# A change to a kernel

A Trainium2 kernel in raw Bass. Each change is traced through the code before it is run; then its result is given, and at the end why.

## The inputs

From the reference program:

~~~python
D_MODEL = 1024
BATCH = 1
SEQ = 1024
DEPTH = 2
N_MIXERS = 2
N_LRU_LAYERS = (DEPTH + N_MIXERS - 1) // N_MIXERS
N_RWKV_LAYERS = DEPTH // N_MIXERS
D_RNN = 1280
LRU_BLOCKS = 10
LRU_BLOCK = D_RNN // LRU_BLOCKS
CONV_WIDTH = 4
LRU_C = 8.0
LRU_MIN_RAD = 0.9
LRU_MAX_RAD = 0.999
RW_HEAD = 64
RW_HEADS = D_MODEL // RW_HEAD
LORA_DECAY = 64
LORA_AAA = 64
LORA_MV = 32
LORA_GATE = 160
N_SHIFT_MIX = 6
RW_GN_EPS = 64e-5
D_FF = ((8 * D_MODEL // 3 + 255) // 256) * 256
D_PLE = 256
RMS_EPS = 1e-6
_first_inputs = first_inputs
_narrow_inputs = first_inputs
DEPTH_2 = 1
CONV_WIDTH_2 = D_MODEL
CONV_SIZE = 31
SSM_WIDTH = D_MODEL // 2
SSM_GROUP = 16
SSM_GROUPS = SSM_WIDTH // SSM_GROUP
SSM_STATE = 64
DT_MIN = 0.001
DT_MAX = 0.1
LN_EPS = 1e-5
IN_SPLITS = (2 * CONV_WIDTH_2, CONV_WIDTH_2, SSM_WIDTH, SSM_WIDTH, D_MODEL, D_MODEL)
IN_WIDTH = sum(IN_SPLITS)
IN_OFFSETS = [int(v) for v in np.cumsum(IN_SPLITS)[:-1]]
_drawn_inputs = setup_inputs
def setup_inputs(seed=0):
    out = dict(first_inputs(seed))
    for name, value in second_inputs(seed + 1).items():
        if name != "x":
            out[name + "_2"] = value
    return out
def setup_inputs(seed=0):
    import zlib
    import numpy as np
    out = dict(_drawn_inputs(seed))
    spreads = {}
    factors = {'conv_b_2': 5.302,
     'conv_ln_gain_2': 3.648,
     'conv_ln_bias_2': 8.0,
     'ssm_lambda_re_2': 64.0,
     'ssm_lambda_im_2': 40.872,
     'ssm_log_dt_2': 44.208,
     'ssm_b_re_2': 57.296,
     'ssm_b_im_2': 58.672,
     'ssm_c_re_2': 58.928,
     'ssm_c_im_2': 56.64,
     'b_ssm_glu_2': 61.1,
     'post_norm_gain_2': 3.592}
    for name, (base, spread) in spreads.items():
        noise = np.random.default_rng([zlib.crc32(name.encode()), seed]).standard_normal(out[name].shape)
        drawn = base * np.exp(spread * noise) if base else spread * noise
        out[name] = jnp.asarray(drawn.astype(out[name].dtype))
    for name, factor in factors.items():
        out[name] = (out[name] * factor).astype(out[name].dtype)
    return out
~~~

## The kernel

This version passes the check below. Parts that the changes do not touch are left out, as marked.

~~~python
import numpy as np
import concourse.bass as bass
from concourse import mybir
from contextlib import ExitStack
P = 128
T = 1024
HALF = 512
D = 1024
DT = D // P
RNN = 1280
RT = RNN // P
FF = 2816
# ... lines 13 to 21 left out
CHUNK = 64
HEAD = 64
# ... lines 24 to 48 left out
    def at(self, n):
        return self.base + n
# ... lines 51 to 59 left out
def build(nc, A, out, stop=None, start=None):
# ... lines 61 to 64 left out
    with ctx:
# ... lines 66 to 93 left out
            def at(self, name, shape, dt, kib):
                return nc.alloc_sbuf_tensor_at(name, shape, dt, offset=self.base + int(kib * 1024))
# ... lines 96 to 119 left out
        pc = sb("rw_pc", [P, DT, T // CHUNK])
# ... lines 121 to 126 left out
        def after(name, n):
            s = sig(name)
            return s.sem, s.at(n)
        def tick(name, by=1):
            return sig(name).sem, by
# ... lines 132 to 145 left out
        class Flow:
# ... lines 147 to 193 left out
            def hi(self, act, upto):
                while self.next_hi <= min(upto, len(self.strips) - 1):
# ... lines 196 to 201 left out
                    act.activation(self.slot(whi, n), self.raw[n], ACT.Copy).then_inc(*tick("w_hi"))
# ... lines 203 to 213 left out
            def half(self, turn, h):
                return ps[self.bank_of[turn]][:, h, :]
# ... lines 216 to 219 left out
            def out(self, turn):
                return tick(f"ps_out_{self.bank_of[turn]}")
# ... lines 222 to 407 left out
        class FastOperand:
# ... lines 409 to 427 left out
            def high(self, act, i, j):
                act.wait_ge(*{0: after("n_raw", j + 1), 1: after("n_raw", 2 * j + 5), 4: after("n_raw", 2 * j + 6),
                              2: after("n_t", j + 1), 3: after("n_t", 2 * j + 6)}[i])
                act.activation(self.hx[i][:, j, :], self.lr[i][:, j, :], ACT.Copy).then_inc(*tick("n_hi"))
            def high_whole(self, act, i):
                act.wait_ge(*after("n_t", 16 if i == 6 else 20))
                act.activation(self.hx[i][:, :, :], self.lr[i][:, :, :], ACT.Copy).then_inc(*tick("n_hi"))
# ... lines 435 to 500 left out
        class LateOperand(FastOperand):
# ... lines 502 to 507 left out
            def high(self, act, i, j):
                act.wait_ge(*{0: after("n_raw", j + 1), 1: after("n_raw", j + 5), 2: after("n_t", j + 1)}[i])
                act.activation(self.hx[i][:, j, :], self.lr[i][:, j, :], ACT.Copy).then_inc(*tick("n_hi"))
            def high_whole(self, act, i):
                act.wait_ge(*(after("n_raw", 12) if i == 4 else after("n_t", {5: 8, 3: 12, 6: 16}[i])))
                act.activation(self.hx[i][:, :, :], self.lr[i][:, :, :], ACT.Copy).then_inc(*tick("n_hi"))
# ... lines 514 to 548 left out
        class FastFeed:
# ... lines 550 to 585 left out
            def emit(self, block, tail, ahead=3):
                W, X, Z, fast, lr = self.W, self.X, self.Z, self.fast, self.lr
# ... lines 588 to 590 left out
                e, s, hx, lx, units = fast.e, fast.s, fast.hx, fast.lx, fast.units
# ... lines 592 to 652 left out
                def _(act):
# ... lines 654 to 665 left out
                    def high(v, i):
                        act.wait_ge(*after(f"x7_in_{i}", 16 * v))
                        act.activation(part(hx, v, i), part(lr, v, i), ACT.Copy).then_inc(*tick("x7_hi"))
                    X.kept_first(act)
                    for q in range(count):
# ... lines 671 to 710 left out
                        if last:
                            act.wait_ge(*after("q_efree", count - inner))
                            Z.high(act, 4)
                            Z.high(act, 5)
# ... lines 715 to 720 left out
                    Z.high(act, 6)
                    Z.high(act, 7)
                    for m in range(2, DT):
                        Z.square(act, m)
                    act.wait_ge(*after("p_in", 16))
                    act.activation(ph, p, ACT.Copy).then_inc(*tick("p_hi"))
                    W.hi(act, at_proj[1])
                    Z.scalar_norm(act)
# ... lines 729 to 743 left out
                def _(dve):
                    def wide(h):
                        return X.rms[:, h * HALF:(h + 1) * HALF].unsqueeze(1).to_broadcast([P, 2, HALF])
# ... lines 747 to 804 left out
                    def low(v, i):
                        dve.wait_ge(*after("x7_hi", 7 * (v - 1) + i + 1))
                        dve.tensor_tensor(part(lx, v, i), part(lr, v, i), part(hx, v, i).bitcast(fp32), ALU.subtract)\
                           .then_inc(*tick("x7_lo"))
                    X.late(dve, fast)
                    for q in range(count):
# ... lines 811 to 826 left out
                        if not more:
                            dve.wait_ge(*after("w_mm", units[q][2] + 1))
                            Z.low(dve, 0)
                            Z.low(dve, 1)
                            Z.sum(dve, 1)
# ... lines 832 to 844 left out
                        if not more:
                            Z.low(dve, 2)
                            Z.low(dve, 3)
# ... lines 848 to 855 left out
                    for m in range(4, DT):
                        Z.low(dve, m)
                    for m in range(2, DT):
                        Z.sum(dve, m)
                    Z.vector_norm(dve)
                    for m in range(DT):
# ... lines 862 to 866 left out
                        Z.scaled(dve, t, at_gate[m]).then_inc(*W.out(W.turn_of[at_gate[m]]))
# ... lines 868 to 919 left out
        PAIRS = T // (2 * CHUNK)
        QD = dram("rw_arbkv", [PAIRS, P, DT, 5, 2 * CHUNK])
        def by_pair(m, j):
            return QD[:, :, m, j, :].rearrange("c p t -> p c t")
        def in_pairs(x):
            return x.rearrange("p (c t) -> p c t", t=2 * CHUNK)
# ... lines 926 to 933 left out
        class SsmPrepare:
            def __init__(self, W, over_h, at, va, cq, spare):
# ... lines 936 to 947 left out
                self.v = {n: over_h(f"sp_{n}", [P, SQ], fp32, 6 + 16 * f * k) for k, n in enumerate(
# ... lines 949 to 996 left out
            def states_out_of(self, act, c):
# ... lines 998 to 1001 left out
                act.activation(self.two[:, :, :].rearrange("p z n -> p (z n)"), W.flat(turn), ACT.Copy).then_inc(*W.out(turn))
# ... lines 1003 to 1020 left out
            def on_vector(self, dve):
# ... lines 1022 to 1072 left out
                def inputs():
                    def wideh(t):
                        return t.unsqueeze(2).to_broadcast([P, SQ, SSM_H])
# ... lines 1076 to 1098 left out
                def states_in(c):
# ... lines 1100 to 1104 left out
                    pr, pi = (pv[:, z, at, :].unsqueeze(3).to_broadcast(dims) for z in range(2))
                    br, bi = (bb[:, z, at, :].unsqueeze(2).to_broadcast(dims) for z in range(2))
                    cmul(self.va[:, 0, :, :, :], self.va[:, 1, :, :, :], pr, pi, br, bi, t, t)
                    dve.engine_nop().then_inc(*tick("sp_va"))
                def states_out(c):
# ... lines 1110 to 1115 left out
                    pr, pi = (pw[:, z, at, :].unsqueeze(3).to_broadcast(dims) for z in range(2))
                    cr, ci = (bc[:, 2 + z, at, :].unsqueeze(2).to_broadcast(dims) for z in range(2))
# ... lines 1118 to 1123 left out
                def feed(c):
# ... lines 1125 to 1127 left out
                    mul(self.dg[:, :, :], const[0:SSM_H, 0, 0:SSM_H].unsqueeze(1).to_broadcast(dims),
                        self.dd[:, 8 * c:8 * c + 8].unsqueeze(2).to_broadcast(dims))
# ... lines 1130 to 1138 left out
                def turn_table():
                    ch(dve.memset(rot[:, 0, :, 0:1], 1.0))
                    ch(dve.memset(rot[:, 1, :, 0:1], 0.0))
                    for i in range(7):
                        m = 1 << i
                        r = self.tmp[:, 0:SQ * m].rearrange("p (q c) -> p q c", q=SQ)
                        wr, wi = (rp[:, 3 + i, z, :].unsqueeze(2).to_broadcast([P, SQ, m]) for z in range(2))
# ... lines 1146 to 1175 left out
        GATE_AT = (0, 1, 2, 3) + tuple(4 + j for j in GATE_OVER)
        KEPT = [f"op_out_{n}_{z}" for n in ("rr", "ks", "aa", "ab", "vv") for z in range(2)]
        KEPT += ["scan_in_a", "scan_in_b", "sc_const"]
        for name in KEPT:
            sig(name)
# ... lines 1181 to 1187 stand in the diff
                self.level = at("sc_level", [P, 5, CHUNK], fp32, 184.75)
                self.first = at("sc_first", [P, CHUNK], fp32, 96.5)
                self.eye = at("sc_eye", [P, CHUNK], fp32, 97)
# ... lines 1191 to 1201 stand in the diff
            MU = {"r": 0, "w": 1, "k": 2, "v": 3, "a": 4, "g": 5}
            def __init__(self, W, xh, xl, tail, pre, stage, early, late, prepare, last_rv, scan):
                self.W, self.xh, self.xl, self.tail, self.pre, self.stage, self.prepare = W, xh, xl, tail, pre, stage, prepare
                self.last_rv, self.scan = last_rv, scan
                tail.next = self
# ... lines 1207 to 1257 left out
            def part(self, pe, n, turn, tiles, xs, signal):
                self.W.enter(pe, turn)
                for i, (j, (h_, l_)) in enumerate(zip(tiles, xs)):
# ... lines 1261 to 1265 left out
            def side(self, pe, m):
# ... lines 1267 to 1272 left out
                for wp, xp in ((whi, xh), (whi, xl), (wlo, xh)):
                    for h in range(2):
                        for j, t in enumerate(turns):
                            rows = slice(j * HEAD, (j + 1) * HEAD)
# ... lines 1277 to 1281 left out
            def gate_part(self, pe, n, turn, i, signal):
# ... lines 1283 to 1286 left out
                for k, (w, x) in enumerate(products):
# ... lines 1288 to 1292 left out
            def scaled(self, dve, j, moved):
# ... lines 1294 to 1296 left out
                groups = (("w", slice(0, HEAD)), ("a", slice(HEAD, P))) if j == 0 else (("g", slice(0, P)),)
                for i, (name, cols) in enumerate(groups):
                    width = cols.stop - cols.start
                    s = self.mu(name) if moved else self.mu1[:, self.MU[name] * DT:(self.MU[name] + 1) * DT]
                    op = dve.tensor_tensor(w[:, :, cols], w[:, :, cols], s.unsqueeze(2).to_broadcast([P, DT, width]), ALU.mult)
# ... lines 1302 to 1323 left out
            def emit(self, block, last_read):
# ... lines 1325 to 1332 left out
                def by_chunk(x):
                    return x.rearrange("p (c t) -> p c t", t=CHUNK)
# ... lines 1335 to 1356 left out
                def _(sp):
# ... lines 1358 to 1375 left out
                    def store(m):
# ... lines 1377 to 1379 left out
                        for i, (name, j) in enumerate((("ks", 0), ("aa", 2), ("rr", 1), ("ab", 3))):
                            sp.wait_ge(*after("op_q", 4 * m + i + 1))
                            if m == DT - 2:
                                sp.dma_start(scan.ops[:, m, j, :], L[name](z)[:, 0:2 * CHUNK])\
                                  .then_inc(*tick("op_out_rr_0" if name == "rr" else "scan_in_b", 16))
# ... lines 1385 to 1389 left out
                    def store_first_pair(m):
                        for i, (name, j) in enumerate((("ks", 0), ("aa", 2), ("rr", 1), ("ab", 3))):
                            sp.wait_ge(*after("op_q", 4 * m + i + 1))
                            src = r_tile(m) if name == "rr" else L[name](m % 2)
                            sp.dma_start(scan.ops[:, m, j, :], src[:, 0:2 * CHUNK]).then_inc(*tick("scan_in_b", 16))
                    def scan_first():
# ... lines 1396 to 1403 left out
                        for k, name in ((0, "scan_in_a"), (4, "scan_in_b")):
# ... lines 1405 to 1407 left out
                        sp.dma_start(scan.ops[:, DT - 2:DT, 4, :], QD[0, :, DT - 2:DT, 4, :]).then_inc(*tick("scan_in_b", 16))
# ... lines 1409 to 1485 left out
                def _(act):
                    def x_high(z, k, src):
                        act.wait_ge(*x_free(z, k))
                        act.activation(xh[:, k, :], src, ACT.Copy).then_inc(*tick("tm_hi"))
# ... lines 1490 to 1508 left out
                    def hidden(j):
                        p = pre[j % 2]
                        act.wait_ge(*after("lora_pre", j + 1))
                        if j == 0:
                            act.activation(p[0:HEAD, :], p[0:HEAD, :], ACT.Tanh).then_inc(*tick("lora_act"))
# ... lines 1514 to 1516 left out
                        act.activation(hid[j][0], p, ACT.Copy).then_inc(*tick("lora_hi"))
                    def put(key, turn, dst):
# ... lines 1519 to 1522 left out
                        act.activation(stage[j % 3], W.flat(turn), ACT.Copy).then_inc(*W.out(turn))
                        act.wait_ge(*W.freed(turn))
                        act.dma_start(dst, in_pairs(stage[j % 3])).then_inc(*tick(f"tm_out_{j % 3}", 16))
                    def put_gate(j):
# ... lines 1527 to 1530 left out
                        act.activation(gates_kept[j], W.flat(turn), ACT.Copy).then_inc(*W.out(turn))
                    def key_out(m):
# ... lines 1533 to 1540 left out
                        act.activation(L["ks"](z), W.flat(turn), ACT.Copy).then_inc(*W.out(turn))
# ... lines 1542 to 1558 left out
                    def powers(m):
# ... lines 1560 to 1567 left out
                        act.activation(pex[:, z, :, 1:1 + CHUNK], by_chunk(L["ss"](z)), ACT.Exp, scale=-DECAY).then_inc(*tick("op_p"))
                        act.wait_ge(*after("op_p", m + 1))
                        act.activation(L["ss"](z), L["ss"](z), ACT.Exp, scale=DECAY).then_inc(*tick("op_pi"))
                        for e in range(2):
                            act.activation(pc[(1 - e) * HEAD:(2 - e) * HEAD, m, :], pex[e * HEAD:(e + 1) * HEAD, z, :, CHUNK], ACT.Copy)\
# ... lines 1573 to 1641 left out
                def _(dve):
# ... lines 1643 to 1703 left out
                    def finish_keys(m):
# ... lines 1705 to 1712 left out
                        dve.scalar_tensor_tensor(out=by_chunk(ks), in0=by_chunk(kk), scalar=-1.0, in1=pex[:, z, :, 0:CHUNK],
                                                 op0=ALU.mult, op1=ALU.mult).then_inc(*tick("op_q"))
                    def finish_rest(m):
# ... lines 1716 to 1722 left out
                        dve.tensor_tensor(by_chunk(rr), by_chunk(rr), pex[:, z, :, 1:1 + CHUNK], ALU.mult).then_inc(*tick("op_q"))
# ... lines 1724 to 1757 left out
                    dve.memset(reset[:, 0:T:CHUNK], 0.0).then_inc(*tick("op_consts"))
# ... lines 1759 to 1793 left out
        def first_layer():
            PART = (5, 5)
            with ExitStack() as c:
# ... lines 1797 to 1815 left out
                fh = [at(f"fast0_xh{i}", [P, 4, HALF], r32, k) for i, k in enumerate(places)]
                fl = [at(f"fast0_xl{i}", [P, 4, HALF], r32, k + 8) for i, k in enumerate(places)]
                fr = [at(f"fast0_xr{i}", [P, 4, HALF], fp32, k + 8) for i, k in enumerate(places)]
# ... lines 1819 to 1836 left out
                pex = at("op_p", [P, 2, T // CHUNK, 1 + CHUNK], fp32, 136)
                ks, sw, ss, aa = (at(f"op_{n}", [P, 2, T], fp32, 144.25 + 8 * k) for k, n in enumerate(("k", "w", "s", "a")))
# ... lines 1839 to 1843 left out
                X = Operand(W, 0, "norm_mix0", xh, xl, rms[:, 0, :], rms[:, 1, :])
                Y = FastOperand(W, "norm_ffn0", fh, fl, fr, ftmp[:, :], rms[:, 0, :], rms[:, 1, :])
                Z = Operand(W, 1, "norm_ple0", zh, zl, rms[:, 0, :], up[:, :], gate[:, :], rms[:, 1, :])
# ... lines 1847 to 1860 left out
                F = FastFeed(W, 0, fast, Y, Z, fr, (p[:, :, :], ph[:, :, :], pl_[:, :, :], gate[:, :], up[:, :], fg))
# ... lines 1862 to 1876 left out
                with nc.Block() as block:
                    @block.sync
                    def _(sp):
# ... lines 1880 to 1888 left out
                        for n in range(RT):
                            if n >= 2:
                                sp.wait_ge(*after("lru_mm", n - 1))
                            for j, name in enumerate(("gate_a", "gate_x")):
# ... lines 1893 to 1900 left out
                    def _(pe):
                        def lru_gates(n):
                            pe.wait_ge(*after(f"gw_in_{n % 2}", 32 * (n // 2 + 1)))
                            pe.wait_ge(*after("conv", 4 * n + 4))
                            for j, t in enumerate(gate_turns[n]):
# ... lines 1906 to 1941 left out
                    def _(act):
# ... lines 1943 to 1955 left out
                        def y_high(n):
# ... lines 1957 to 1959 left out
                            act.activation(ys[n][0], raw_y[n], ACT.Copy).then_inc(*tick("y_hi"))
# ... lines 1961 to 1993 left out
                        for m, s in enumerate(at_out[0]):
# ... lines 1995 to 1997 left out
                        for m, s in enumerate(at_out[1]):
# ... lines 1999 to 2014 left out
                    def _(pl):
# ... lines 2016 to 2028 left out
                        for m, s in enumerate(at_out[0]):
# ... lines 2030 to 2032 left out
                        for m, s in enumerate(at_out[1]):
# ... lines 2034 to 2040 left out
                    def _(dve):
# ... lines 2042 to 2046 left out
                        for n, v in enumerate((RMS_EPS, GN_EPS, LN_EPS, 0.0, RMS_EPS * RMS_EPS)):
# ... lines 2048 to 2084 left out
                        def conv(n):
                            if n > 0:
                                dve.wait_ge(*after("conv", 4 * n))
                            dve.tensor_copy(rec[:, 0:3], col(9, n).to_broadcast([P, 3])).then_inc(*tick("rec_lead"))
# ... lines 2089 to 2141 left out
                        for m, s in enumerate(at_out[0]):
                            add(0, m, s)
                        for m, s in enumerate(at_out[1]):
# ... lines 2145 to 2168 left out
                W.passed()
                operands_passed(2)
        @stage
        def rwkv_scan(QD, pc, o, room):
            NC = T // CHUNK
# ... lines 2174 to 2180 stand in the diff
                                                           room.S, room.grown)
            bank = [ps[b // 2][:, b % 2, :] for b in range(8)]
            eight = [b.rearrange("p (m t) -> p m t", m=DT) for b in bank]
            four = [b.rearrange("p (m t) -> p m t", m=4) for b in bank]
            paired = [b.rearrange("p (e g t) -> p e g t", e=2, g=4) for b in bank]
# ... lines 2186 to 2189 left out
            def half(e):
                return slice(e * HEAD, (e + 1) * HEAD)
            def by_m(t):
                return t.unsqueeze(1).to_broadcast([P, DT, CHUNK])
            def part(t, l, b):
                return t.rearrange("p m (g b c) -> p (m g) b c", b=2, c=2 << l)[:, :, b, :]
            def part_of_tile(t, l, b):
                return t.rearrange("p (g b c) -> p g b c", b=2, c=2 << l)[:, :, b, :]
            def part_of_two(t, l):
                return t.rearrange("p e (g b c) -> p e g b c", b=2, c=2 << l)[:, :, :, 0, :]
# ... lines 2200 to 2208 left out
            for n in PERIODS:
                for j in range(5):
                    if step(n, j) is not None:
                        order[step(n, j)] = len(order)
                        if STEPS[j][1] < LEVELS - 1:
# ... lines 2214 to 2232 left out
            for n in PERIODS:
                if chunk(n - 3) and n - 3 < NC - 1:
                    claim(("S", n - 3))
                if chunk(n + 1):
                    claim_score(n + 1)
                if chunk(n - 2):
                    claim(("Z", n - 2))
                if turned_in(n, 2):
                    claim_time(*turned_in(n, 2))
                if chunk(n - 2):
                    claim(("U", n - 2), 2)
# ... lines 2244 to 2246 left out
            def place(key):
                return 4 + turn[key] % RING
# ... lines 2249 to 2254 left out
            def out(key):
                return tick(f"ring_{turn[key] % RING}")
# ... lines 2257 to 2259 left out
            with nc.Block() as block:
                @block.sync
                def _(sp):
# ... lines 2263 to 2265 left out
                    def load_a(n):
                        sp.wait_ge(*after("sc_raw", 2 * n + 2))
                        sp.wait_ge(*after("sc_first", 2 * n + 2))
                        for e in range(2):
                            sp.dma_start(G[half(1 - e), n % 4, e, :, 0:CHUNK], QD[n // 2, half(e), :, AT, (n % 2) * CHUNK:(n % 2 + 1) * CHUNK])\
# ... lines 2271 to 2290 left out
                def _(pe):
                    def score(n):
                        x = ops[:, :, :, (n % 2) * CHUNK:(n % 2 + 1) * CHUNK]
                        for h in range(2):
                            if n < 2:
                                pe.wait_ge(*(after("scan_in_a", 16) if h == 0 else after("scan_in_b", 144)))
# ... lines 2297 to 2303 left out
                            for m in range(4 * h, 4 * h + 4):
                                for z, src in enumerate((BT, KT)):
                                    for e in range(2):
                                        r = half(1 - e if z == 0 else e)
                                        mm = pe.matmul(four[place(("score", n, h, e))][r, m - 4 * h, :].rearrange("p (j t) -> p j t", j=2),
# ... lines 2309 to 2311 left out
                    def in_time(p, name):
# ... lines 2313 to 2317 left out
                        for m in range(DT):
                            for e in range(2):
                                mm = pe.transpose(eight[place(("time", p, name, e))][:, m, :],
                                                  ops[half(e), m, TURNED[name], :], seye[half(e), :])
                        mm.then_inc(*tick("pe_time"))
                    def grow(w):
# ... lines 2324 to 2329 left out
                        pe.wait_ge(*after("sc_NT", iw + 1))
                        for m in range(DT):
                            mw = pe.matmul(part_of_two(paired[iw % 2][half(m % 2), :, m // 2, :], lw), NT[:, iw % NTS, m, :],
                                           part_of_two(XT[:, cw % TURNS, :, m, :], lw), start=True, stop=True)
                        mw.then_inc(*tick("pe_W"))
                    def spread(x):
                        cx, lx = x
                        ix = order[x]
                        pe.wait_ge(*after("sc_W", 4 * ix + 4))
# ... lines 2339 to 2347 stand in the diff
                            grow(w)
                        if x is not None:
                            spread(x)
                    def zed(n):
                        pe.wait_ge(*gone(("score", n, 1, 1)))
# ... lines 2353 to 2355 left out
                        enter(pe, ("Z", n))
                        for m in range(DT):
                            for e in range(2):
                                mm = pe.matmul(eight[place(("Z", n))][half(e), m, :], G[:, n % 4, e, m, 0:CHUNK], UV[:, n % 4, e, m, :],
                                               start=True, stop=True)
                        mm.then_inc(*tick("pe_Z"))
                    def u_step(n):
                        pe.wait_ge(*after("sc_XX", order[n, LEVELS - 1] + 1))
                        pe.wait_ge(*gone(("Z", n)))
# ... lines 2365 to 2371 stand in the diff
                        pe.wait_ge(*gone(("U", n)))
                        pe.wait_ge(*gone(("time", n // 2, "B", 1)))
                        enter(pe, ("S", n))
                        for m in range(DT):
                            for e in range(2):
                                mm = pe.matmul(eight[place(("S", n))][half(1 - e), m, :], BK[:, n % 4, e, m, :], UV[:, n % 4, e, m, :],
                                               start=True, stop=True)
                        mm.then_inc(*tick("pe_S"))
                    def out_of_state(n):
# ... lines 2381 to 2384 left out
                        for m in range(DT):
                            for e in range(2):
                                mm = pe.matmul(eight[place(("y", n))][half(e), m, :], UV[half(1 - e), n % 4, e, m, :],
                                               rt[half(1 - e), m, a * CHUNK:(a + 1) * CHUNK],
                                               start=(m == 0), stop=False, skip_group_check=True)
                        mm.then_inc(*tick("pe_ys"))
                    def out_of_scores(n):
                        pe.wait_ge(*gone(("U", n)))
                        for m in range(DT):
                            for e in range(2):
                                mm = pe.matmul(eight[place(("y", n))][half(e), m, :], UV[:, n % 4, e, m, :],
                                               G[:, n % 4, e, m, CHUNK:2 * CHUNK], start=False, stop=(m == DT - 1), skip_group_check=True)
# ... lines 2397 to 2422 left out
                def _(act):
                    def w_out(w):
                        if w is None:
                            return
                        c, l = w
                        i = order[w]
                        act.wait_ge(*after("pe_W", i + 1))
                        if c == 0:
# ... lines 2431 to 2437 stand in the diff
                        if n == 2:
                            act.wait_ge(*after("op_out_aa_0", 0))
                        if n >= 4:
                            act.wait_ge(*after("sc_NT", order[n - 4, LEVELS - 1] + 1))
                        for e in range(2):
                            act.activation(Gx[n % 4][half(1 - e), :, :], G[half(1 - e), n % 4, e, :, 0:CHUNK], ACT.Copy).then_inc(*tick("sc_raw"))
                    def time_out(p, name, e, a):
                        dst = UV if name == "V" else BK
                        act.wait_ge(*after("pe_time", 3 * p + 1 + ("K", "B", "V").index(name)))
                        if p >= 2:
                            act.wait_ge(*(after("pe_y", 2 * p - 2) if name == "V" else after("pe_S", 2 * p - 3 + a)))
                        act.activation(dst[half(1 - e if name == "B" else e), (2 * p + a) % 4, e, :, :],
                                       eight[place(("time", p, name, e))][half(a), :, :], ACT.Copy).then_inc(*out(("time", p, name, e)))
                    def z_out(n):
# ... lines 2452 to 2458 stand in the diff
                           .then_inc(*out(("U", n)))
                    def y_out(n):
                        act.wait_ge(*after("pe_y", n + 1))
                        act.activation(o[:, :, n * CHUNK:(n + 1) * CHUNK], eight[place(("y", n))], ACT.Copy).then_inc(*out(("y", n)))
                    to_gx(0)
# ... lines 2464 to 2491 left out
                        if chunk(n - 2):
                            u_out(n - 2)
                        if not even and turned_in(n, 4):
                            for e in range(2):
                                time_out(*turned_in(n, 4), e, 0)
# ... lines 2497 to 2511 stand in the diff
                            if e == 1:
                                pl.wait_ge(*after("sc_first", 2 * n + 1))
                            pl.tensor_tensor(XX[half(e), n % 4, :, :], G[half(1 - e), n % 4, e, :, 0:CHUNK], by_m(sfirst[:, :])[half(1 - e), :, :],
                                             ALU.mult).then_inc(*tick("sc_first"))
                        pl.wait_ge(*after("sc_first", 2 * n + 2))
                        pl.tensor_tensor(x, x, by_m(seye[:, :]), ALU.add).then_inc(*tick("sc_eye_added"))
                    def level(w):
# ... lines 2519 to 2521 left out
                        i = order[w]
                        pl.wait_ge(*after("sc_raw", 2 * n + 2))
                        if i >= NTS:
                            pl.wait_ge(*after("pe_W", i - NTS + 1))
                        pl.tensor_tensor(NT[:, i % NTS, :, :], Gx[n % 4], by_m(slevel[:, l, :]), ALU.mult)\
# ... lines 2527 to 2543 stand in the diff
                        if chunk(n + 1):
                            begin(n + 1)
                @block.vector
                def _(dve):
                    def score_out(n):
# ... lines 2549 to 2551 left out
                        for h in range(2):
# ... lines 2553 to 2555 left out
                            for e in range(2):
                                dve.tensor_tensor(G[:, n % 4, e, 4 * h:4 * h + 4, :], four[place(("score", n, h, e))],
                                                  smask[:, :, :].rearrange("p a t -> p (a t)").unsqueeze(1).to_broadcast([P, 4, P]),
                                                  ALU.mult).then_inc(*out(("score", n, h, e)))
                    def turn_over(n, name):
                        for e in range(2):
                            dve.transpose(XT[half(1 - e), n % TURNS, e, :, :].rearrange("p m t -> p (m t)"),
                                          XX[half(e), n % 4, :, :].rearrange("p m t -> p (m t)")).then_inc(*tick(name))
                    def turned(n):
                        dve.wait_ge(*after("sc_eye_added", n + 1))
                        if n >= TURNS:
                            dve.wait_ge(*after("pe_W", order[n - TURNS, LEVELS - 1] + 1))
                        turn_over(n, "sc_turned")
                    def x_out(x):
# ... lines 2570 to 2576 left out
                        mine = part(XX[:, n % 4, :, :], l, 1)
                        dve.tensor_tensor(mine, part(eight[2 + k % 2], l, 1), mine, ALU.add).then_inc(*tick("sc_XX"))
                        if l < LEVELS - 1:
                            dve.wait_ge(*after("sc_XX", k + 1))
                            turn_over(n, "sc_XT")
                    def u_out(n):
                        dve.wait_ge(*after("pe_U", n + 1))
                        dve.tensor_copy(UV[half(0), n % 4, 1, :, :], eight[place(("U", n))][half(0), :, :]).then_inc(*out(("U", n)))
                    def state_out(n):
# ... lines 2586 to 2599 stand in the diff
                    dve.wait_ge(*after("sc_clear", 1))
                    dve.wait_ge(*after("sc_const", 64))
                    score_out(0)
# ... lines 2603 to 2608 stand in the diff
                        if chunk(n + 1):
                            score_out(n + 1)
                        x_out(before(n, 2))
                        x_out(before(n, 3))
                        if chunk(n + 1):
# ... lines 2614 to 2617 left out
            passed({"sc_const": 64, "scan_in_a": 16, "scan_in_b": 144})
            passed({f"at_in_{k}": 32 * ((NC - k + 3) // 4) for k in range(4)})
            passed({"rt_in": 32 * PAIRS, "sc_SU": 2 * NC, "pe_score": 2 * NC, "pe_time": 3 * PAIRS, "sc_raw": 2 * NC, "sc_first": 2 * NC, "sc_turned": 2 * NC,
                    "sc_XT": 2 * len(turned_order), "sc_zero": LEVELS})
            passed({n: 16 * (PAIRS - 1) for n in ("ops_in_ar", "ops_in_bk", "ops_in_v")})
            passed({f"ring_{b}": sum(incs[b::RING]) for b in range(RING)})
            passed({n: len(order) for n in ("pe_W", "pe_XX", "sc_NT", "sc_XX")})
            passed({"sc_W": 4 * len(order), "sc_clear": 1})
            passed({n: NC for n in ("sc_eye_added", "pe_Z", "pe_U", "pe_ys", "pe_y", "sc_S")})
            passed({"pe_S": NC - 1})
        class TimeMixOut:
# ... lines 2629 to 2636 left out
            def emit(self, block, Y, fast):
# ... lines 2638 to 2696 left out
                def _(act):
# ... lines 2698 to 2702 left out
                    def roots(q):
                        for k in (2 * q, 2 * q + 1):
# ... lines 2705 to 2707 left out
                            act.activation(self.rs[k % 4], W.flat(self.vars[k]), ACT.Ln, scale=1.0 / HEAD, bias=eps[:, 1:2])\
# ... lines 2709 to 2712 left out
                    def high(k):
                        act.wait_ge(*after("ro_gated", k + 1))
                        act.activation(self.hi[:, k, :], o[:, k, :], ACT.Copy).then_inc(*tick("ro_hi"))
# ... lines 2716 to 2736 left out
                    for m, n in enumerate(at):
# ... lines 2738 to 2749 left out
                def _(pl):
                    for m, n in enumerate(at):
# ... lines 2752 to 2758 left out
                def _(dve):
                    def centre(k):
                        dve.wait_ge(*after("ro_sum", k + 1))
                        dve.scalar_tensor_tensor(out=o[:, k, :], in0=W.flat(self.sums[k]), scalar=-1.0 / HEAD, in1=o[:, k, :],
# ... lines 2763 to 2786 left out
                    for m, n in enumerate(at):
# ... lines 2788 to 2857 left out
        class HybridIn:
            LEAD = TAPS - 1
            AT_ONCE = 7
            def __init__(self, W, xh, xl, tail, room):
# ... lines 2862 to 2873 left out
                for j, (kind, i) in enumerate(self.order):
# ... lines 2875 to 2881 left out
            def emit(self, block, last_read):
# ... lines 2883 to 2889 left out
                func = {"zc": ACT.Silu, "u": ACT.Copy, "zs": ACT.Silu, "gc": ACT.Sigmoid, "gs": ACT.Sigmoid}
# ... lines 2891 to 2943 left out
                def _(act):
# ... lines 2945 to 2952 left out
                    for m in range(DT):
                        act.wait_ge(*after("x12", m + 1))
                        act.activation(xh[:, m, :], tmp[m % 2], ACT.Copy).then_inc(*tick("x12_hi"))
# ... lines 2956 to 3089 left out
        def second_layer():
            with ExitStack() as c:
                with ExitStack() as c2:
                    o = sb("rw_o", [P, DT, T], fp32, c2)
                    rwkv_scan(QD, pc, o, rooms[0])
# ... lines 3095 to 3124 left out
                X = LateOperand(W, "norm_ffn1", fh, fl, fr, None, rms[:, 0, :], rms[:, 1, :])
                Z = Operand(W, 0, "norm_ple1", zh, zl, rms[:, 0, :], up[:, :], gate[:, :], rms[:, 1, :])
# ... lines 3127 to 3148 left out
        def hybrid():
            with ExitStack() as c:
# ... lines 3151 to 3174 left out
                with nc.Block() as block:
# ... lines 3176 to 3254 left out
                    def _(act):
# ... lines 3256 to 3263 left out
                        def y_high(m):
                            act.wait_ge(*after("glu_z", m + 1))
                            act.wait_ge(*after("w_mm", at_glu[-1] + 1))
                            act.activation(yh[:, m, :], y[:, m, :], ACT.Copy).then_inc(*tick("y_hi"))
                        def c_high(k):
                            act.wait_ge(*after("ln_y", k + 1))
                            act.activation(ch[:, k, :], H[:, k, :], ACT.Copy).then_inc(*tick("c_hi"))
# ... lines 3271 to 3287 left out
                        for m in range(DT):
                            W.hi(act, at_so[m] + 2)
                            act.wait_ge(*after("co_added", m + 1))
                            act.activation(mh[:, m, :], H[:, m, :], ACT.Copy).then_inc(*tick("m_hi"))
# ... lines 3292 to 3390 left out
        class SsmTail:
# ... lines 3392 to 3400 left out
            def high(self, act, m, y):
                act.wait_ge(*after("sy_t", m + 1))
                act.activation(self.yh[:, m, :], y[:, m, :], ACT.Copy).then_inc(*tick("y_hi"))
# ... lines 3404 to 3409 left out
        def ssm(block, at, early, y, tail):
# ... lines 3411 to 3437 left out
            def _(pe):
# ... lines 3439 to 3463 left out
                def place(k, g):
                    return ps[3 - k % 2][:, g % 2, (g // 2) * P:(g // 2 + 1) * P]
# ... lines 3466 to 3519 left out
            def _(act):
                def turned(k):
                    act.wait_ge(*after("pe_ut", k + 1))
                    act.activation(ut[:, 8 * k:8 * k + 8, :].rearrange("p g c -> p (g c)"), flat[1], ACT.Copy).then_inc(*tick("su_t"))
                def states(k):
# ... lines 3525 to 3527 left out
                    act.activation(b[:, k % 2, :, :, :].rearrange("p z q c -> p (z q c)"), flat[2], ACT.Copy).then_inc(*tick("sb_b"))
                def chunks(k):
# ... lines 3530 to 3532 left out
                    act.activation(uc[:, k % 2, :, :, :].rearrange("p g j h -> p j g h"),
                                   flat[0].rearrange("p (j g h) -> p j g h", j=SC, g=8), ACT.Copy).then_inc(*tick("su_c"))
# ... lines 3535 to 3690 left out
~~~

## The check

Each version is built for the chip and then run in the instruction-level simulator with its race detector on. The run must end, and the outputs must be finite and agree with the reference within bounds. A version can fail by a data race, a semaphore race, a deadlock, NaN or inf, wrong values, a read of memory that it has not written, or a refusal by the build. The simulator fills memory that was never written with NaN and refuses most reads of bytes that still belong to an earlier tile.

## Change 1, to the kernel above

~~~diff
--- before.py
+++ after.py
@@ -1181,7 +1181,7 @@
         class ScanRoom:
             def __init__(self, at):
                 self.G = at("sc_G", [P, 4, 2, DT, P], fp32, 32)
-                self.Z = at("sc_Z", [P, 2, DT, HEAD], fp32, 64)
+                self.Z = at("sc_Z", [P, DT, HEAD], fp32, 64)
                 self.ops = at("sc_ops", [P, DT, 5, 2 * CHUNK], fp32, 72)
                 self.rt = at("sc_rt", [P, DT, 2 * CHUNK], fp32, 92)
                 self.mask = at("sc_mask", [P, 2, CHUNK], fp32, 96)
@@ -1191,11 +1191,11 @@
                 self.UV = at("sc_UV", [P, 4, 2, DT, HEAD], fp32, 97.25)
                 self.XX = at("sc_XX", [P, 4, DT, CHUNK], fp32, 113.25)
                 self.XT = at("sc_XT", [P, 3, 2, DT, CHUNK], fp32, 121.25)
-                self.NT = at("sc_NT", [P, 5, DT, CHUNK], fp32, 133.25)
-                self.Wt = [at(f"sc_Wt{l}", [P, DT, CHUNK], fp32, k) for l, k in enumerate((144.25, 146.25, 150.25, 68, 70))]
-                self.grown = at("sc_grown", [P, DT, HEAD], fp32, 148.25)
+                self.NT = at("sc_NT", [P, 4, DT, CHUNK], fp32, 133.25)
+                self.Wt = [at(f"sc_Wt{l}", [P, DT, 2, CHUNK], fp32, k) for l, k in enumerate((144.25, 172.25, 148.25, 176.25, 68))]
+                self.grown = at("sc_grown", [P, DT, HEAD], fp32, 141.25)
                 self.BK = at("sc_BK", [P, 4, 2, DT, HEAD], fp32, 152.25)
-                self.S = at("sc_S", [P, 2, DT, HEAD], fp32, 176.25)
+                self.S = at("sc_S", [P, DT, HEAD], fp32, 66)
                 early, late = at("sc_Gx", [P, 2, DT, CHUNK], fp32, 180.25), at("sc_Gy", [P, 2, DT, CHUNK], fp32, 168.25)
                 self.Gx = [early[:, 0, :, :], early[:, 1, :, :], late[:, 0, :, :], late[:, 1, :, :]]
         class TimeMixIn:
@@ -2174,7 +2174,7 @@
             PAIRS = NC // 2
             LEVELS = 5
             RING = 4
-            NTS = 5
+            NTS = 4
             TURNS = 3
             smask, slevel, sfirst, seye, ops, rt = room.mask, room.level, room.first, room.eye, room.ops, room.rt
             G, BK, UV, XX, XT, Gx, NT, Wt, Z, S, grown = (room.G, room.BK, room.UV, room.XX, room.XT, room.Gx, room.NT, room.Wt, room.Z,
@@ -2339,9 +2339,8 @@
                         if ix >= 2:
                             pe.wait_ge(*after("sc_XX", ix - 1))
                         for m in range(DT):
-                            for e in range(2):
-                                mx = pe.matmul(part_of_tile(eight[2 + ix % 2][half(e), m, :], lx, 1), Wt[lx][half(e), m, :],
-                                               part_of_tile(XX[half(e), cx % 4, m, :], lx, 1), start=True, stop=True)
+                            mx = pe.matmul(part_of_tile(eight[2 + ix % 2][:, m, :], lx, 1), Wt[lx][:, m, :, :],
+                                           part_of_tile(XX[:, cx % 4, m, :], lx, 1), start=True, stop=True)
                         mx.then_inc(*tick("pe_XX"))
                     def inverse(w, x):
                         if w is not None:
@@ -2365,7 +2364,7 @@
                         enter(pe, ("U", n))
                         for m in range(DT):
                             for e in range(2):
-                                mm = pe.matmul(eight[place(("U", n))][half(1 - e), m, :], XX[half(e), n % 4, m, :], Z[half(e), n % 2, m, :],
+                                mm = pe.matmul(eight[place(("U", n))][half(1 - e), m, :], XX[half(e), n % 4, m, :], Z[half(e), m, :],
                                                start=True, stop=True)
                         mm.then_inc(*tick("pe_U"))
                     def state(n):
@@ -2431,7 +2430,7 @@
                             act.wait_ge(*after("sc_zero", l + 1))
                         for q in range(2):
                             for e in range(2):
-                                act.activation(part_of_two(Wt[l][half(e), q:DT:2, :], l), part_of_two(paired[i % 2][half(q), e, :, :], l),
+                                act.activation(part_of_two(Wt[l][half(e), q:DT:2, e, :], l), part_of_two(paired[i % 2][half(q), e, :, :], l),
                                                ACT.Copy).then_inc(*tick("sc_W"))
                     def to_gx(n):
                         act.wait_ge(*gone(("score", n, 1, 1)))
@@ -2452,7 +2451,9 @@
                         act.wait_ge(*after("pe_Z", n + 1))
                         if n == 0:
                             act.wait_ge(*after("op_out_ab_0", 0))
-                        act.activation(Z[:, n % 2, :, :], eight[place(("Z", n))], ACT.Copy).then_inc(*out(("Z", n)))
+                        if n >= 1:
+                            act.wait_ge(*after("pe_U", n))
+                        act.activation(Z[:, :, :], eight[place(("Z", n))], ACT.Copy).then_inc(*out(("Z", n)))
                     def u_out(n):
                         act.wait_ge(*after("pe_U", n + 1))
                         act.activation(UV[half(1), n % 4, 0, :, :], eight[place(("U", n))][half(1), :, :], ACT.Copy)\
@@ -2497,15 +2498,17 @@
                 @block.gpsimd
                 def _(pl):
                     def zero(l):
-                        pl.wait_ge(*after(("op_out_ks_0", "op_out_ks_0", "op_out_ks_1", "op_out_ab_1", "op_out_ab_1")[l], 0))
-                        pl.memset(Wt[l][:, :, :], 0.0).then_inc(*tick("sc_zero"))
+                        pl.wait_ge(*after(("op_out_ks_0", "op_out_aa_1", "op_out_ks_1", "op_out_aa_1", "op_out_ab_1")[l], 0))
+                        if l >= 1:
+                            pl.wait_ge(*after("scan_in_b", 144))
+                        pl.memset(Wt[l][:, :, :, :], 0.0).then_inc(*tick("sc_zero"))
                     def begin(n):
                         x = XX[:, n % 4, :, :]
                         pl.wait_ge(*gone(("score", n, 1, 1)))
                         if n >= 4:
                             pl.wait_ge(*after("pe_U", n - 3))
                         if n == 0:
-                            pl.wait_ge(*after("sc_zero", 2))
+                            pl.wait_ge(*after("sc_zero", 1))
                         else:
                             pl.wait_ge(*after("sc_NT", max(i for (c, l), i in order.items() if c + LAG[l] < n) + 1))
                         for e in range(2):
@@ -2527,17 +2530,16 @@
                           .then_inc(*tick("sc_NT"))
                     def keep(n):
                         pl.wait_ge(*gone(("S", n)))
-                        pl.tensor_tensor(S[:, 1 - n % 2, :, :], grown[:, :, :], pc[:, :, n:n + 1].to_broadcast([P, DT, HEAD]), ALU.mult)\
+                        pl.tensor_tensor(S[:, :, :], grown[:, :, :], pc[:, :, n:n + 1].to_broadcast([P, DT, HEAD]), ALU.mult)\
                           .then_inc(*tick("sc_S"))
                     zero(0)
-                    zero(1)
                     pl.wait_ge(*after("sc_const", 64))
                     begin(0)
                     for n in PERIODS:
                         for j in range(5):
                             level(step(n, j))
                             if n == 0 and j == 0:
-                                for l in range(2, LEVELS):
+                                for l in range(1, LEVELS):
                                     zero(l)
                             if j == 1 and chunk(n - 3) and n - 3 < NC - 1:
                                 keep(n - 3)
@@ -2586,14 +2588,13 @@
                         a = n % 2
                         dve.wait_ge(*after("pe_S", n + 1))
                         dve.wait_ge(*after("sc_S", n + 1))
-                        dve.tensor_tensor(grown[:, :, :], eight[place(("S", n))], S[:, a, :, :], ALU.add).then_inc(*out(("S", n)))
+                        dve.tensor_tensor(grown[:, :, :], eight[place(("S", n))], S[:, :, :], ALU.add).then_inc(*out(("S", n)))
                         dve.wait_ge(*gone(("S", n)))
                         if n >= 3:
                             dve.wait_ge(*after("pe_y", n - 2))
                         for e in range(2):
                             dve.tensor_tensor(UV[half(1 - e), (n + 1) % 4, e, :, :], grown[half(1 - e), :, :],
                                               pc[half(1 - e), :, n:n + 1].to_broadcast([HEAD, DT, HEAD]), ALU.mult).then_inc(*tick("sc_SU"))
-                    dve.memset(S[:, 0, :, :], 0.0).then_inc(*tick("sc_S"))
                     for e in range(2):
                         dve.memset(UV[half(1 - e), 0, e, :, :], 0.0).then_inc(*tick("sc_SU"))
                     dve.memset(XT[:, :, :, :, :], 0.0).then_inc(*tick("sc_clear"))
@@ -2603,6 +2604,9 @@
                     turned(0)
                     for n in PERIODS:
                         x_out(before(n, 0))
+                        if n == 2:
+                            dve.wait_ge(*after("op_out_ab_0", 0))
+                            dve.memset(S[:, :, :], 0.0).then_inc(*tick("sc_S"))
                         if chunk(n - 3) and n - 3 < NC - 1:
                             state_out(n - 3)
                         x_out(before(n, 1))
~~~

### Trace

1. The diff, in order.
 - ScanRoom: `Z` becomes [P, DT, HEAD] at 64. `NT` has 4 slots. The five `Wt` become [P, DT, 2, CHUNK] at 144.25, 172.25, 148.25, 176.25 and 68. `grown` moves to 141.25; `S` becomes [P, DT, HEAD] at 66.
 - `NTS = 4`.
 - `spread`: one 128-row matmul per m replaces two 64-row ones.
 - `u_step`: `Z` loses its slot index.
 - `w_out`: writes `Wt[l][half(e), q:DT:2, e, :]`.
 - `z_out`: adds a wait on `pe_U`, drops the slot.
 - `zero`, `begin`: new waits; `begin(0)` needs `sc_zero` 1.
 - `keep`: one `S`. `zero(1)` moves after the first `level`.
 - `state_out`: one `S`. Its memset moves to period 2, after `op_out_ab_0`.

2. Space. Does any new range overlap another? `G` is 4·2·8·128·4 = 32 KiB, 32–64. `Z` is 2 KiB, 64–66; `S` 66–68; `Wt[4]` 4 KiB, 68–72; `ops` 20 KiB, 72–92. `UV` is 97.25–113.25, `XX` to 121.25, `XT` to 133.25, `NT` 8 KiB to 141.25, `grown` to 143.25. `Wt[0]` is 144.25–148.25, `Wt[2]` 148.25–152.25, `BK` to 168.25, `Gy` to 172.25, `Wt[1]` to 176.25, `Wt[3]` to 180.25, `Gx` to 184.25, and `level` starts at 184.75. Every range is disjoint from its neighbours.

3. Do earlier DMAs still read the new places? `ks` is at 144.25 (z=1 at 148.25) and `aa` at 168.25 (z=1 at 172.25). `Wt[0]` covers 144.25–148.25 under `op_out_ks_0`, exactly the union that the old `zero(0)` and `zero(1)` covered under that wait. `Wt[1]` lies on `aa` z=1 and waits `op_out_aa_1`; `Wt[2]` lies on `ks` z=1 and waits `op_out_ks_1`.
 The first-pair stores of m = 6 and 7 read the first 512 bytes of such tiles and signal `scan_in_b`. `Wt[2]` now covers 148.25–148.75, where the old one began at 150.25. The added `pl.wait_ge(*after("scan_in_b", 144))` covers that. `Wt[4]` waits `op_out_ab_1` as the old tiles at 68 and 70 did.

4. `Wt[3]` at 176.25 waits `op_out_aa_1`, which names a neighbouring tile. Is 176.25–180.25 pending? The earlier owner is in left-out lines. The old code memset 176.25–178.25 at the start of the DVE stream with no wait at all; the new memset is later, behind `begin(0)` and `scan_in_b`. The printed lines show no pending reader of the upper 2 KiB.

5. `S` at 66–68 was the second `Z` slot. The `z_out` guard for it was `op_out_ab_0`, and the moved memset carries the same wait. Is the memset in time? It runs in period 2; `state_out(0)` runs in period 3 and waits `sc_S` 1. The counts: memset 1, `keep(0..14)` 15, total 16 = NC, as `passed` says.

6. One `S` slot: can `keep` overwrite a value still needed? `state_out(n)` reads `S` into `grown` and signals the ring; `keep(n)` starts with `gone(("S", n))`, so the read is finished. `state_out(n+1)` waits `sc_S` n+2, which is memset plus `keep(0..n)`, so it reads the new `S`, and `grown` is no longer read by `keep`. For n = 0: 1 before, 2 after. For n = 14: waits 15, then `keep(14)` makes 16. Both directions are ordered by semaphores.

7. One `Z` slot: `z_out(n)` for n ≥ 1 waits `pe_U` n, meaning `u_step(n-1)` has completed. At n = 1 the value is 1, at n = 15 it is 15. Could this hang? On the same queue `u_out(n-1)` waited for `pe_U` n one period earlier, so the count is already reached. No cycle arises.

8. `NTS = 4`: `level` waits `pe_W` i-3 for i ≥ 4, so i = 4 waits for 1, which is the grow that read slot 0. The race is closed. Is there a deadlock? Five levels run per period, so the fifth, i = 4 in a full period, needs grow 0 of the same period. That grow needs `sc_NT` of its own index and a turned X, whose `begin` stands at the end of the previous Pool period. `keep(n-3)` after j = 1 needs PE `state` and DVE `state_out`, which need `sc_S` from the period before. No printed dependency runs from grow i-4 to a Pool instruction after level i. `LAG` and `step` are left out, but the order i-4 before i is by construction.

9. Zeroing order. `zero(0)` gives `sc_zero` 1, and `begin(0)` waits 1; a leftover 2 would have hung, since `zero(1)` now comes later. After `level(step(0,0))` come `zero(1..4)`, total 5 = LEVELS. `w_out` with c = 0 waits `sc_zero` l+1, so (0,1) waits 2. Do later chunks skip it safely? ACT takes (0,l) before (1,l). PE learns of the zeros through `sc_W`. `zero(1)` needs nothing of `w_out`, so no cycle.

10. The wide `spread`. Stationary `Wt[lx][:, m, :, :]` is [128, 2, 64], 128 columns; moving is `part_of_tile(XX[:, cx % 4, m, :], lx, 1)` on 128 partitions; output is 128 partitions of bank 2 + ix % 2. Column e·64+t lands on partition e·64+t, which is `half(e)`, as before. Are the off-diagonal blocks zero? The memset takes all of `Wt[l]`, and `w_out` writes only rows `half(e)` with column block e, so rows of half 0 contribute zero to output half 1. By the Trainium skill page "TensorE: Matmul & The Clock Gate", the result is `lhsT.T @ rhs` with a 128×128 stationary operand, so the size is legal. A two-dimensional free pattern is contiguous here, one step-1 run of 128; the Trainium skill places later dims along the partition ("SBUF — State Buffer").

11. Could 0 × NaN enter? The contraction now includes the other half of `XX`. `begin(n)` writes both halves, e = 0 and 1, then adds the identity; grow and `sc_turned` come after that. So all 128 rows are written before any spread of that chunk. Zero times finite stays zero.

12. `Wt` rewriting for (c+1, l): ACT waits `pe_W` i+1. The Trainium skill page "TensorE: Matmul & The Clock Gate" states that matmuls complete in program order, so a spread issued before that grow has finished reading. The matmul shape does not alter this order.

13. Shapes in `w_out`: `Wt[l][half(e), q:DT:2, e, :]` is [64, 4, 64], and `part_of_two` splits the last axis; the source `paired[i % 2][half(q), e, :, :]` is [64, 4, 64]. They match, with four `sc_W` increments per step as before.

14. Weighing. No fault was met. The riskiest new access is the 128-row product over a `Wt` whose off-diagonal blocks come from memsets moved into old operand tiles; `pl.memset(Wt[l][:, :, :, :], 0.0)` behind `scan_in_b` 144 and the c = 0 wait closes it. What remains open is the left-out owner of 176.25. The forecast is a pass.

Verdict before the run: it passes the check (chance of passing: 87 in 100).

### Result

The version passed the check. It also gave the right result on a Trainium2 chip.

## Why change 1 passed

A near version failed with a data race:

~~~text
RaceCondition: Single-core race (core 0)
WRITE(sc_Wt1_333) without proper synchronization with prior op READ(op_a_293) that updates signal5 to 65, but this WRITE only waited on signal5 >= 49. The prior op is SDMA packets on HWDGE queue of SP (qSPDynamicHW) engines 0,1,2,3,4,5,6,7,8,9,10,11,12,13,14,15 (#292 on engine 0).
Prior Instruction I-12716 :  SP DMACopy out=[dt.float32@rw_arbkv_set+4736:[[5120, 128], [655360, 8], [1, 128]]] in=[dt.float32@op_a_293_set+1024:[[2048, 128], [128, 8], [1, 128]]] queue=qSPDynamicHW mode=Copy oob_is_err=True cce_op=AluOpType.bypass single_packet=False ant_dge_precooked=True  update:S[signal5]+=16
[cut]
~~~

From that version to this one:

~~~diff
--- before.py
+++ after.py
@@ -2499,5 +2499,5 @@
                 def _(pl):
                     def zero(l):
-                        pl.wait_ge(*after(("op_out_ks_0", "op_out_ks_0", "op_out_ks_1", "op_out_ab_1", "op_out_ab_1")[l], 0))
+                        pl.wait_ge(*after(("op_out_ks_0", "op_out_aa_1", "op_out_ks_1", "op_out_aa_1", "op_out_ab_1")[l], 0))
                         if l >= 1:
                             pl.wait_ge(*after("scan_in_b", 144))
~~~

The riskiest place is the memset of the moved `Wt[1]`. At 172.25 to 176.25 KiB it lies exactly on the z=1 half of the old `aa` tile (base 168.25, 4 KiB per half), where the previous kernel placed nothing of the scan. The line that keeps it right is the new tuple in `zero`, whose entry for l=1 is `"op_out_aa_1"`.

The near version has `"op_out_ks_0"` there. Its message names a WRITE of `sc_Wt1` against a READ of `op_a` at offset 1024, which is the z=1 half. The destination offset 4736 is 7·640 + 256, so the read is the m=7, j=2 store. That store takes signal5 to 65, while the write had waited only for 49: one increment of 16 was missing. Signal5 is therefore very likely `op_out_aa_1`. The repair changes two entries of the tuple, l=1 and l=3; `zero(3)` runs after `zero(1)` on the same queue, so it is the l=1 entry that removed this race.

The near version already had the `scan_in_b` wait at 144, and it did not help. A wait for 144 on signal5 would have covered 65, so `scan_in_b` is not the semaphore that this store raises. The DMA skill page adds that completion is not FIFO per issuing engine, so the count of other DMAs need not stand in for this store's own. The deciding rule, from the message and that page, is that the overwrite must be ordered after the store that reads those bytes is complete, as a wait for that store's full count does.

The trace in hindsight. The forecast was right. Step 3 decided it by matching `Wt[1]` to `aa` z=1 and to `op_out_aa_1`; the near run confirms that pairing. Step 14 credits the wrong guard: it says that `scan_in_b` 144 and the c = 0 wait close the risk of the moved memsets, but the near version had both and raced; for `Wt[1]` the `op_out_aa_1` wait of step 3 closes it. Step 4 rests on the left-out owner of 176.25 KiB, step 8 on the left-out `step` and `LAG` ("by construction"), and step 12 on the unprinted order of spreads before later grows. The pass settles the step 4 and step 8 doubts for the checker; the correct chip result agrees but does not by itself prove the ordering.

To carry over. When a scratch buffer is moved onto bytes that earlier DMA stores read, check that its first write waits for the semaphore of the store covering those exact bytes, half by half, and do not count a different store's semaphore as cover without showing that it proves this store complete.
